# A change to a kernel

A Trainium2 kernel in raw Bass. Each change is traced through the code before it is run; then its result is given, and at the end why.

## The inputs

From the reference program:

~~~python
D_MODEL = 1024
BATCH = 1
SEQ = 512
DEPTH = 2
DEC_BATCH = 8
DEC_SEQ = 16
PAST_LEN = 512
CHUNK = 64
WINDOW = 128
N_WIN_CHUNKS = WINDOW // CHUNK
HEAD_DIM = 64
HEADS_A = 8
KV_HEADS_A = 2
GROUP = HEADS_A // KV_HEADS_A
SWA_SCALE = HEAD_DIM ** -0.5
HEADS_B = 8
Q_LORA = 384
KV_LORA = 128
NOPE_DIM = 64
ROPE_DIM = 32
V_DIM = 64
MLA_SCALE = (NOPE_DIM + ROPE_DIM) ** -0.5
ROPE_THETA = 10000.0
Q_BLOCK = 128
IN_SPLITS = (HEADS_A * HEAD_DIM, KV_HEADS_A * HEAD_DIM, KV_HEADS_A * HEAD_DIM, Q_LORA, KV_LORA, ROPE_DIM)
IN_W = sum(IN_SPLITS)
NUM_BUCKETS = 32
MAX_DIST = 128
D_FF = 2816
CONV_W = 3
ALPHA = (2 * DEPTH) ** 0.25
BETA = (8 * DEPTH) ** -0.25
LN_EPS = 1e-5
RMS_EPS = 1e-6
kernel_name = 'hybrid_swa_mla_convglu_stream_step'
f32 = jnp.float32
_drawn_inputs = setup_inputs
def setup_inputs(seed: int = 0) -> dict:
    key = jax.random.key(seed)
    ks = iter(jax.random.split(key, 32))
    def nrm(shape, scale):
        return jax.random.normal(next(ks), shape, f32) * scale
    L = DEPTH
    return {
        'x_prompt': nrm((BATCH, SEQ, D_MODEL), 1.0),
        'x_sample': nrm((DEC_BATCH, DEC_SEQ, D_MODEL), 1.0),
        'cache_swa_k': nrm((L, DEC_BATCH, WINDOW, KV_HEADS_A, HEAD_DIM), 1.0),
        'cache_swa_v': nrm((L, DEC_BATCH, WINDOW, KV_HEADS_A, HEAD_DIM), 1.0),
        'cache_mla_ckv': nrm((L, DEC_BATCH, PAST_LEN, KV_LORA), 1.0),
        'cache_mla_krope': nrm((L, DEC_BATCH, PAST_LEN, ROPE_DIM), 1.0),
        'state_conv': nrm((L, DEC_BATCH, CONV_W - 1, D_FF), 1.0),
        'rel_bias': nrm((NUM_BUCKETS, HEADS_A), 0.5),
        'w_in': nrm((L, D_MODEL, IN_W), D_MODEL ** -0.5),
        'attn_sinks': nrm((L, HEADS_A), 1.0),
        'q_norm': 1.0 + nrm((L, Q_LORA), 0.02),
        'w_uq': nrm((L, Q_LORA, HEADS_B, NOPE_DIM + ROPE_DIM), Q_LORA ** -0.5),
        'kv_norm': 1.0 + nrm((L, KV_LORA), 0.02),
        'w_uk': nrm((L, KV_LORA, HEADS_B, NOPE_DIM), KV_LORA ** -0.5),
        'w_uv': nrm((L, KV_LORA, HEADS_B, V_DIM), KV_LORA ** -0.5),
        'w_proj_a': nrm((L, HEADS_A * HEAD_DIM, D_MODEL), (HEADS_A * HEAD_DIM) ** -0.5),
        'w_proj_b': nrm((L, HEADS_B * V_DIM, D_MODEL), (HEADS_B * V_DIM) ** -0.5),
        'w_gate': nrm((L, D_MODEL, 2 * D_MODEL), D_MODEL ** -0.5),
        'b_gate': nrm((L, 2 * D_MODEL), 0.02),
        'w_out': nrm((L, D_MODEL, D_MODEL), D_MODEL ** -0.5 * BETA),
        'ln1_g': 1.0 + nrm((L, D_MODEL), 0.02),
        'ln1_b': nrm((L, D_MODEL), 0.02),
        'w_up': nrm((L, D_MODEL, 2 * D_FF), D_MODEL ** -0.5),
        'conv_w': nrm((L, CONV_W, D_FF), CONV_W ** -0.5),
        'conv_b': nrm((L, D_FF), 0.02),
        'w_down': nrm((L, D_FF, D_MODEL), D_FF ** -0.5 * BETA),
        'ln2_g': 1.0 + nrm((L, D_MODEL), 0.02),
        'ln2_b': nrm((L, D_MODEL), 0.02),
    }
def setup_inputs(seed=0):
    import zlib
    import numpy as np
    out = dict(_drawn_inputs(seed))
    spreads = {}
    factors = {'cache_mla_ckv': 2.826,
     'cache_mla_krope': 5.388,
     'rel_bias': 3.221,
     'attn_sinks': 8.0,
     'q_norm': 8.0,
     'kv_norm': 2.977,
     'b_gate': 8.0,
     'conv_b': 8.0}
    for name, (base, spread) in spreads.items():
        noise = np.random.default_rng([zlib.crc32(name.encode()), seed]).standard_normal(out[name].shape)
        drawn = base * np.exp(spread * noise) if base else spread * noise
        out[name] = __import__('jax').numpy.asarray(drawn.astype(out[name].dtype))
    for name, factor in factors.items():
        out[name] = (out[name] * factor).astype(out[name].dtype)
    return out
~~~

## The kernel

This version passes the check below. Parts that the changes do not touch are left out, as marked.

~~~python
from contextlib import ExitStack
import numpy as np
import concourse.bass as bass
from concourse import mybir
F32 = mybir.dt.float32
F32R = mybir.dt.float32r
ALU = mybir.AluOpType
ACT = mybir.ActivationFunctionType
AX = mybir.AxisListType.X
P = 128
DEPTH, D, SEQ, NREQ, TDEC, PAST, CHUNK, WINDOW = 2, 1024, 512, 8, 16, 512, 64, 128
# ... lines 12 to 17 stand in the diff
QL, KVL, ROPE, NOPE, VD = 384, 128, 32, 64, 64
KQ = QL // P
DFF, CW = 2816, 3
NF = DFF // P
F1, F2 = 12, 10
BUCKETS = 32
ALPHA = (2 * DEPTH) ** 0.25
SWA_SCALE = HD ** -0.5
MLA_SCALE = (NOPE + ROPE) ** -0.5
LN_EPS, RMS_EPS = 1e-5, 1e-6
NEG = -(2.0 ** 100)
NB = SEQ // P
# ... lines 30 to 36 left out
SLAB_W = (Z_W + UQ_W + [2048] * KD + [2048] * 4 + [2048] * 4 + [2048] * F1 + [F1 * P] * KD + [2048] * F2 + [F2 * P] * KD)
# ... lines 38 to 43 left out
S_DN1 = S_UP1 + F1
# ... lines 45 to 56 left out
J_DN1 = J_UP1 + 2 * F1
# ... lines 58 to 64 left out
USERS = ([(0, 1), (2, 3), (4, 4), (5, 6), (9, 10), (J_KA, J_VA), (J_NOPE + 3,) * 2, (J_ROPE[3],) * 2]
         + [None] * KD + [(J_PROJ + 4 * k + 1, J_PROJ + 4 * k + 3) for k in range(4)]
         + [(before_norm(J_OUT, 2 * k), before_norm(J_OUT, 2 * k + 1)) for k in range(4)]
         + [(J_UP1 + 2 * k, J_UP1 + 2 * k + 1) for k in range(F1)] + [(J_DN1 + k,) * 2 for k in range(KD)]
# ... lines 69 to 99 left out
def build(nc, inp, out):
    ctx = ExitStack()
    with ctx:
        def sb(name, shape, dt=F32):
            return ctx.enter_context(nc.sbuf_tensor(name, shape, dt))
        x_hi = sb("x_hi", [P, KD, T], F32R)
        x_lo = sb("x_lo", [P, KD, T], F32R)
        w_raw = sb("w_raw", [P, 2, 2048])
        w_hi = sb("w_hi", [P, 2, 2048], F32R)
        w_lo = sb("w_lo", [P, 2, 2048], F32R)
# ... lines 110 to 127 left out
        def place(name, at, shape, dt=F32):
            size = int(np.prod(shape[1:]))
            used[0] = max(used[0], at + size)
            with ExitStack() as s:
                if at:
                    s.enter_context(nc.sbuf_tensor("below_" + name, [P, at], F32))
                return s.enter_context(nc.sbuf_tensor(name, shape, dt))
# ... lines 135 to 189 left out
        h_lo = place("h_lo", KD * T, [P, KD, T], F32R)
        ya_hi = place("ya_hi", 16 * T, [P, 4, T], F32R)
        ya_lo = place("ya_lo", 20 * T, [P, 4, T], F32R)
        yb_hi = place("yb_hi", 24 * T, [P, 4, T], F32R)
        yb_lo = place("yb_lo", 28 * T, [P, 4, T], F32R)
        gates = place("gates", 32 * T, [P, 3, 2, T])
        mix_a = place("mix_a", 38 * T, [P, T])
        mix_b = place("mix_b", 39 * T, [P, T])
        x_in = place("x_in", 16 * T, [P, KD, T])
        res = place("res", 16 * T, [P, KD, T])
        mean = place("mean", 34 * T, [P, T])
        sum_d = place("sum_d", 35 * T, [P, T])
        sum_sq = place("sum_sq", 36 * T, [P, T])
# ... lines 203 to 208 stand in the diff
        f_conv = place("f_conv", 12 * T + EXT + 2, [P, EXT + 2])
        f_gelu = place("f_gelu", 12 * T + 2 * (EXT + 2), [P, EXT + 2])
        assert 3 * (EXT + 2) <= 4 * T
        hf_lo = place("hf_lo", 24 * T, [P, F1, T], F32R)
        f_h = place("f_h", 36 * T, [P, T])
        rel_sb = place("rel_sb", 0, [BUCKETS, HEADS])
        hot_sb = place("hot_sb", T, [BUCKETS, REL])
        ctx.enter_context(nc.sbuf_tensor("arena", [P, used[0]], F32))
        ps = ctx.enter_context(nc.psum_tensor("ps", [P, 8, 512], F32))
        def sem(name):
            return ctx.enter_context(nc.semaphore(name))
        raw_loaded = [sem("raw_loaded0"), sem("raw_loaded1")]
        raw_free, whi_ready, wlo_ready = sem("raw_free"), sem("whi_ready"), sem("wlo_ready")
        low_made = sem("low_made")
        job_done, job_taken = sem("job_done"), sem("job_taken")
        table_loaded, consts_loaded = sem("table_loaded"), sem("consts_loaded")
        x_loaded = [sem("x_loaded%d" % k) for k in range(4)]
        table_done, table_stored, bias_loaded = sem("table_done"), sem("table_stored"), sem("bias_loaded")
        bias_tab, bias_masked = sem("bias_tab"), sem("bias_masked")
        par_loaded = sem("par_loaded")
        sinks_ready = sem("sinks_ready")
        sq_ready, rms_std, cq_scaled, cq_hi_ready, cq_lo_ready = (
            sem("sq_ready"), sem("rms_std"), sem("cq_scaled"), sem("cq_hi_ready"), sem("cq_lo_ready"))
        ckv_ready, kr_ready = sem("ckv_ready"), sem("kr_ready")
        qr_ready, qrs_ready, exp_table = sem("qr_ready"), sem("qrs_ready"), sem("exp_table")
        bs_loaded = sem("bs_loaded")
        mask_made, rows_loaded = sem("mask_made"), sem("rows_loaded")
        rotated_loaded = [sem("rotated_loaded0"), sem("rotated_loaded1")]
        kn_even, kn_odd, v_b_ready = sem("kn_even"), sem("kn_odd"), sem("v_b_ready")
        scores_done, peak_ready, exp_ready, probs_ready = (
            sem("scores_done"), sem("peak_ready"), sem("exp_ready"), sem("probs_ready"))
        turned, turned_act, turned_dve, out_done, out_taken = (
            sem("turned"), sem("turned_act"), sem("turned_dve"), sem("out_done"), sem("out_taken"))
        yb_hi_ready, ya_hi_ready, ya_lo_ready = sem("yb_hi_ready"), sem("ya_hi_ready"), sem("ya_lo_ready")
        yb_lo_ready = sem("yb_lo_ready")
        gates_ready, mixed, h_hi_ready, h_lo_ready = sem("gates_ready"), sem("mixed"), sem("h_hi_ready"), sem("h_lo_ready")
        gate_done, gate_taken = sem("gate_done"), sem("gate_taken")
        gate_stored = [sem("gate_stored%d" % k) for k in range(2)]
        gate_loaded = [sem("gate_loaded%d" % k) for k in range(3)]
        res_ready, first_ready, shift_ready, shifted, sq_made = (
            sem("res_ready"), sem("first_ready"), sem("shift_ready"), sem("shifted"), sem("sq_made"))
        added_d, added_sq, first_half_done = sem("added_d"), sem("added_sq"), sem("first_half_done")
        def by_half(name):
            return [sem(name + "0"), sem(name + "1")]
        shifted_h, sq_made_h, added_d_h, added_sq_h = (
            by_half("shifted_h"), by_half("sq_made_h"), by_half("added_d_h"), by_half("added_sq_h"))
        mean_ready, mean_sq, var_ready, ln_std = (
            by_half("mean_ready"), by_half("mean_sq"), by_half("var_ready"), by_half("ln_std"))
        centred, ln_scaled, xn_hi, xn_lo = by_half("centred"), by_half("ln_scaled"), by_half("xn_hi"), by_half("xn_lo")
        ext_ready, conv_ready, gelu_ready, fh_ready, fh_hi_ready, fh_lo_ready = (
# ... lines 259 to 264 stand in the diff
        dve_chain = sem("dve_chain")
        N_STORE = 5
        KF = KD - 2
        N_PAR = 11
        N_ROWS = 3
        gate_dram = nc.dram_tensor("gate_logits", (2 * KD, P, T), F32).ap()
        mask_dram = nc.dram_tensor("mask_rows", (2, NB, SEQ), F32).ap()
        table_dram = nc.dram_tensor("bias_table", (P * (PITCH + 1),), F32).ap()
        def cols(a):
            return slice(a * HT, (a + 1) * HT)
        def halves(ap):
            return ap.rearrange("p (a n) -> p a n", a=2)
        def pair(n, parts=slice(0, P)):
            k = 2 * (n % 4)
# ... lines 279 to 284 stand in the diff
            eng.sem_inc(settled, 1)
        def turned_copy(u, half):
            kind, i, g = UNITS[u]
            b, bank = u % 2, 4 + half
            if kind == "Ap":
                nk = 1 if i == 0 else 2
                to = probs_t[:, b, :].rearrange("p (k g t q) -> p g t k q", k=2, g=GROUPS, t=2)[:, half, :, 0:nk, :]
                return to, ps[:, bank, :].rearrange("p (t k q) -> p t k q", t=2, k=2)[:, :, 0:nk, :]
            if kind == "As":
                rows = slice(0, TDEC) if half else slice(0, P)
                return probs_t[rows, b, half * P:half * P + P], ps[rows, bank, 0:P]
            if kind == "Bp":
                nk = i + 1
                to = probs_t[:, b, :].rearrange("p (k h q) -> p k h q", k=4, h=2)[:, 0:nk, half, :]
                return to, ps[:, bank, 0:nk * P].rearrange("p (k q) -> p k q", q=P)
            if half:
                return probs_t[64:64 + TDEC, b, PAST:PAST + P], ps[0:TDEC, bank, 0:P]
            return probs_t[:, b, 0:PAST], ps[:, bank, 0:PAST]
        def row(t, j):
            if isinstance(j, int):
                return t[:, j, :]
            return t[:, bass.ds(j, 1), :].rearrange("p a n -> p (a n)")
# ... lines 307 to 312 left out
        def _(sp):
# ... lines 314 to 322 left out
            for layer in range(DEPTH):
                def load_slab(s, slab=None, first=None):
                    sp.wait_ge(raw_free, layer * NS + (s if slab is None else slab) + 1)
                    settle(sp)
                    w = SLAB_W[s % NS]
                    at_ = (s if slab is None else slab) + (4 if s >= S_OUT else 0)
# ... lines 329 to 354 left out
                def load_loop(s0, n, per):
                    settle(sp)
                    with sp.Fori(0, n) as i:
                        for k in range(per):
                            load_slab(s0 + k, s0 + k + i * per)
# ... lines 360 to 416 left out
                sp.wait_ge(job_taken, layer * NJ + J_VA + 2)
# ... lines 418 to 433 left out
                sp.wait_ge(job_taken, layer * NJ + J_ROPE[3] + 2)
# ... lines 435 to 442 left out
                def load_cache(r):
# ... lines 444 to 448 left out
                    row = lambda name: inp[name][bass.ds(layer * NREQ + r, 1)].rearrange("a p n -> p (a n)")
                    sp.dma_start(ckvc[:, r % 2, :], row("ckvc")).then_inc(bs_loaded, 16)
                    sp.dma_start(ckvc_t[:], row("ckvc_t")).then_inc(bs_loaded, 16)
                    sp.dma_start(krc_t[ROPE:2 * ROPE, :], row("krc_t")).then_inc(bs_loaded, 16)
# ... lines 453 to 488 left out
            for a in range(2):
                for k in range(KD):
                    sp.wait_ge(y_ready, a * KD + k + 1)
                    sp.dma_start(out["y_t"][:, k, cols(a)], res[:, k, cols(a)]).then_inc(y_stored, 16)
# ... lines 493 to 496 left out
        def _(pool):
# ... lines 498 to 503 left out
            def low(s, slab, layer=0, made=0):
                for half in range(2):
# ... lines 506 to 512 left out
                    pool.tensor_tensor(w_lo[:, s % 2, c], w_raw[:, s % 2, c],
                                       w_hi[:, s % 2, c].bitcast(F32), ALU.subtract).then_inc(wlo_ready, 1)
# ... lines 515 to 538 left out
        def _(act):
# ... lines 540 to 545 left out
            for a in range(2):
                for k in range(KD):
                    act.wait_ge(x_loaded[2 * a + k // 4], 16)
                    A(x_hi[:, k, cols(a)], x_in[:, k, cols(a)], ACT.Copy).then_inc(xn_hi[a], 1)
                    if a == 0 and k in (3, 7):
                        s = k // 4
                        act.wait_ge(raw_loaded[s], 16)
                        for half in range(2):
                            c = half_slab(s, half)
                            A(w_hi[:, s, c], w_raw[:, s, c], ACT.Copy).then_inc(whi_ready, 1)
            third_high(third_z[0], 2, 32)
            for layer in range(DEPTH):
                def high(s, i=0, per=0, jper=0, halves_=(0, 1)):
                    slab = s + i * per
                    for half in halves_:
# ... lines 561 to 563 left out
                        else:
                            act.wait_ge(job_done, layer * NJ + (JC + USERS[s - 2][half] + 1) + i * jper)
                        c = half_slab(s, half)
                        A(w_hi[:, s % 2, c], w_raw[:, s % 2, c], ACT.Copy).then_inc(whi_ready, 1)
                def job(n):
                    act.wait_ge(job_done, layer * NJ + JC + n + 1)
                def taken(n):
                    act.wait_ge(job_taken, layer * NJ + n + 2)
# ... lines 572 to 578 left out
                for k, (n, width) in enumerate(((J_SCQ, QL), (J_SCKV, KVL))):
                    job(n)
                    A(halves(rms[:, k, :]), pair(n), ACT.Sqrt, bias=RMS_EPS, scale=1.0 / width).then_inc(rms_std, 1)
# ... lines 582 to 585 left out
                for k in range(4):
                    job(J_KN + k)
                    A(kb[0:NOPE, 2 * k, :], ps[0:NOPE, 2 * ((J_KN + k) % 4), :], ACT.Copy).then_inc(kn_even, 1)
                for k in range(NB):
                    job(J_V + k)
                    A(v_b[:, k, :], ps[:, 2 * ((J_V + k) % 4), :], ACT.Copy).then_inc(v_b_ready, 1)
# ... lines 592 to 661 left out
                for k in range(4):
                    act.wait_ge(job_taken, layer * NJ + J_UV + 2)
# ... lines 664 to 676 left out
                def shift(job0):
                    act.wait_ge(job_done, layer * NJ + JC + job0 + J_SHIFT + 1)
                    A(halves(mean[:]), pair(job0 + J_SHIFT), ACT.Copy, scale=-1.0 / P).then_inc(shift_ready, 1)
                def square(which, k):
# ... lines 681 to 684 left out
                    A(sq[:, k % 2, :], res[:, k, :], ACT.Square).then_inc(sq_made, 1)
                def square_half(which, a, k):
# ... lines 687 to 689 left out
                    A(sq[:, k % 2, cols(a)], res[:, k, cols(a)], ACT.Square).then_inc(sq_made_h[a], 1)
                def moments(which, job0, a):
# ... lines 692 to 695 left out
                    else:
                        act.wait_ge(job_done, layer * NJ + JC + job0 + J_SUM + 1)
# ... lines 698 to 742 left out
                def feed(j, k, jj, job0, n_first, ahead):
                    act.wait_ge(job_done, layer * NJ + JC + n_first + 2 * jj + 1)
# ... lines 745 to 761 left out
                    A(row(hf_hi, jj), f_h[:], ACT.Copy).then_inc(fh_hi_ready, 1)
# ... lines 763 to 796 left out
        def _(dve):
# ... lines 798 to 805 left out
            TT, TSC, STT = dve.tensor_tensor, dve.tensor_scalar, dve.scalar_tensor_tensor
            dve.sem_inc(job_taken, 1)
# ... lines 808 to 812 left out
            dve.tensor_copy(tab_sb[:], ps[0:HEADS, 0, 0:REL]).then_inc(bias_tab, 1)
# ... lines 814 to 818 left out
            def weights_low(to, high, s, half, count):
                c = half_slab(s, half)
                dve.wait_ge(whi_ready, count)
                TT(to[:, c], w_raw[:, s % 2, c], high[:, c].bitcast(F32), ALU.subtract).then_inc(low_made, 1)
# ... lines 823 to 826 left out
            for layer in range(DEPTH):
                restart()
                def job(n):
                    dve.wait_ge(job_done, layer * NJ + JC + n + 1)
                def take(n, to, src=None):
                    job(n)
                    dve.tensor_copy(to, pair(n) if src is None else src).then_inc(job_taken, 1)
# ... lines 834 to 839 left out
                TT(halves(kr_t[:, 1, :]), pair(J_KR, slice(32, 64)), halves(sin_t[32:64, :]), ALU.mult
                   ).then_inc(job_taken, 1)
                dve.wait_ge(job_taken, layer * NJ + J_KR + 2)
                TT(kr_r, kr_t[:, 0, :], kr_t[:, 1, :], ALU.add).then_inc(kr_ready, 1)
                TSC(nsink_p[:], sink_p[:], -1.0, None, ALU.mult).then_inc(sinks_ready, 1)
                TSC(nsink_s[:], sink_s[:], -1.0, None, ALU.mult).then_inc(sinks_ready, 1)
                def take_queries(n, to, streams):
# ... lines 847 to 851 left out
                    dve.tensor_copy(streams, src.rearrange("p (c r t) -> p c r t", c=streams.shape[1], t=TDEC)
                                    ).then_inc(job_taken, 1)
# ... lines 854 to 857 left out
                for k, n in enumerate((J_SCQ, J_SCKV)):
                    dve.wait_ge(rms_std, layer * 2 + k + 1)
                    link(dve.reciprocal(rms[:, k, :], rms[:, k, :]))
                    dve.sem_inc(job_taken, 1)
# ... lines 862 to 866 left out
                for k in range(KQ):
                    dve.wait_ge(cq_hi_ready, layer * KQ + k + 1)
                    TT(cq_lo[:, k, :], cqz[:, k, :], cq_hi[:, k, :].bitcast(F32), ALU.subtract).then_inc(cq_lo_ready, 1)
# ... lines 870 to 875 left out
                for k in range(4):
                    job(J_KN + k)
                    dve.tensor_copy(kb[0:NOPE, 2 * k + 1, :], ps[NOPE:P, 2 * ((J_KN + k) % 4), :]).then_inc(kn_odd, 1)
                    dve.wait_ge(kn_even, layer * 4 + k + 1)
                    dve.wait_ge(kn_odd, layer * 4 + k + 1)
                    dve.sem_inc(job_taken, 1)
                for k in range(NB):
                    dve.wait_ge(v_b_ready, layer * NB + k + 1)
                    dve.sem_inc(job_taken, 1)
                take(J_VN, v_new.rearrange("p a n -> p (a n)"), flat(2 * (J_VN % 4), 1024, slice(0, TDEC)))
                take(J_CN, ckv_new.rearrange("p a n -> p (a n)"), flat(2 * (J_CN % 4), 1024, slice(0, TDEC)))
                for k in range(4):
# ... lines 888 to 893 left out
                    dve.tensor_copy(q_nope[:, k, :], src[:, 1, SEQ - HT:]).then_inc(job_taken, 1)
                for k in range(2):
                    n0, n1 = J_ROPE[2 * k:2 * k + 2]
                    job(n0)
                    TT(halves(cqz[:, 0, :]), pair(n0), halves(cos_t[:]), ALU.mult).then_inc(job_taken, 1)
                    job(n1)
                    TT(halves(cqz[:, 1, :]), pair(n1), halves(sin_t[:]), ALU.mult).then_inc(job_taken, 1)
                    dve.wait_ge(job_taken, layer * NJ + n1 + 2)
                    TT(q_r[k][:], cqz[:, 0, :], cqz[:, 1, :], ALU.add).then_inc(qr_ready, 1)
                    dve.wait_ge(qr_ready, layer * 2 + k + 1)
                    if k == 0:
# ... lines 905 to 909 left out
                        ins.then_inc(job_taken, 1)
# ... lines 911 to 914 left out
                def peaks(u):
# ... lines 916 to 918 left out
                    if kind == "Ap":
# ... lines 920 to 926 left out
                        link(STT(two(st_nm[:, b, :]), two(st_mx[:, b, :]), -1.0, heads(nsink_p[:]), ALU.mult, ALU.min))
                        TT(two(st_d[:, b, :]), two(st_nm[:, b, :]), heads(sink_p[:]), ALU.add).then_inc(peak_ready, 1)
                    elif kind == "As":
                        sc = ps[:, 2 * b, 0:SKEYS]
                        link(STT(sc, sc, SWA_SCALE, bias_s[:], ALU.mult, ALU.add))
                        link(dve.tensor_reduce(st_mx[:, b, 0:1], sc, AX, ALU.max))
                        link(STT(st_nm[:, b, 0:1], st_mx[:, b, 0:1], -1.0, nsink_s[:], ALU.mult, ALU.min))
                        TT(st_d[:, b, 0:1], st_nm[:, b, 0:1], sink_s[:], ALU.add).then_inc(peak_ready, 1)
                    else:
                        if kind == "Bp":
                            m = 2
                            link(dve.tensor_reduce(st_mx[:, b, 0:2], ps[:, 2 * b:2 * b + 2, 0:(i + 1) * P], AX, ALU.max))
# ... lines 939 to 941 left out
                        TSC(st_nm[:, b, 0:m], st_mx[:, b, 0:m], -MLA_SCALE, None, ALU.mult).then_inc(peak_ready, 1)
                def normalise(u):
# ... lines 944 to 947 left out
                    if kind[0] == "A":
                        link(TT(st_sum[:, b, 0:m], st_sum[:, b, 0:m], st_es[:, b, 0:m], ALU.add))
                    link(dve.reciprocal(st_ri[:, b, 0:m], st_sum[:, b, 0:m]))
                    n = {"Ap": P if i == 0 else WB, "As": SKEYS, "Bp": (i + 1) * P, "Bs": BKEYS}[kind]
                    for t in range(m):
                        pr = probs[:, b, t * (1024 // m):t * (1024 // m) + n]
                        ins = TSC(pr, pr, st_ri[:, b, t:t + 1], None, ALU.mult)
# ... lines 955 to 960 left out
                def take_out(u):
                    kind, i, g = UNITS[u]
                    o = ps[:, 6, :]
# ... lines 964 to 966 left out
                    elif kind == "As":
                        s0 = SEQ + i * TDEC
                        dve.tensor_copy(y_a[0:HD, :, s0:s0 + TDEC], o[0:HD, 0:HD].rearrange("p (t q) -> p t q", t=GH))
                        to, src = y_a[HD:P, :, s0:s0 + TDEC], o[HD:P, HD:P].rearrange("p (t q) -> p t q", t=GH)
# ... lines 971 to 995 left out
                for k in range(4):
                    dve.wait_ge(ya_hi_ready, layer * 4 + k + 1)
                    TT(ya_lo[:, k, :], y_a[:, k, :], ya_hi[:, k, :].bitcast(F32), ALU.subtract).then_inc(ya_lo_ready, 1)
                take(J_UV, y_b[:, :, SEQ:], ps[:, 2 * (J_UV % 4), :].rearrange("p (k n) -> p k n", k=4))
                for k in range(4):
                    dve.wait_ge(yb_hi_ready, layer * 4 + k + 1)
                    TT(yb_lo[:, k, :], y_b[:, k, :], yb_hi[:, k, :].bitcast(F32), ALU.subtract).then_inc(yb_lo_ready, 1)
                for j in range(KD):
                    for k, to in ((0, mix_a), (1, mix_b)):
                        dve.wait_ge(gates_ready, layer * (2 * KD) + 2 * j + k + 1)
                        job(J_PROJ + 2 * j + k)
                        TT(halves(to[:]), pair(J_PROJ + 2 * j + k), halves(gates[:, j % 3, k, :]), ALU.mult
                           ).then_inc(job_taken, 1)
                    dve.wait_ge(job_taken, layer * NJ + J_PROJ + 2 * j + 3)
                    TT(mix_a[:], mix_a[:], mix_b[:], ALU.add).then_inc(mixed, 1)
                    dve.wait_ge(h_hi_ready, layer * KD + j + 1)
                    TT(h_lo[:, j, :], mix_a[:], h_hi[:, j, :].bitcast(F32), ALU.subtract).then_inc(h_lo_ready, 1)
# ... lines 1013 to 1021 stand in the diff
                    base = layer * 2 + which
                    dve.wait_ge(job_taken, layer * NJ + job0 + J_SHIFT + 1)
                    dve.wait_ge(shift_ready, base + 1)
                    dve.sem_inc(job_taken, 1)
                    for k in range(2):
                        TT(res[:, k, :], res[:, k, :], mean[:], ALU.add).then_inc(shifted, 1)
                def last_sum(which, n, k):
                    job(n)
                    TT(halves(res[:, k, :]), pair(n), halves(res[:, k, :]), ALU.add).then_inc(shifted, 1)
                    dve.wait_ge(shifted, (layer * 2 + which) * KF + k + 1)
                    dve.sem_inc(job_taken, 1)
                def add_d(which, k):
# ... lines 1034 to 1038 left out
                    TT(sum_d[:], res[:, 0, :] if k == 1 else sum_d[:], res[:, k, :], ALU.add).then_inc(added_d, 1)
                def add_sq(which, k):
# ... lines 1041 to 1044 left out
                    TT(sum_sq[:], sq[:, 0, :] if k == 1 else sum_sq[:], sq[:, k % 2, :], ALU.add).then_inc(added_sq, 1)
                def add_d_half(which, a):
# ... lines 1047 to 1049 left out
                    TT(sum_d[:, cols(a)], sum_d[:, cols(a)], res[:, KF, cols(a)], ALU.add).then_inc(added_d_h[a], 1)
                def add_sq_half(which, a):
# ... lines 1052 to 1054 left out
                    TT(sum_sq[:, cols(a)], sum_sq[:, cols(a)], sq[:, 0, cols(a)], ALU.add).then_inc(added_sq_h[a], 1)
                def last_sum_half(which, n, a, k):
# ... lines 1057 to 1061 left out
                    TT(res[:, k, cols(a)], one(n, a), res[:, k, cols(a)], ALU.add).then_inc(shifted_h[a], 1)
                    if a == 1:
                        dve.wait_ge(shifted_h[1], base * 2 + k - KF + 1)
                        dve.sem_inc(job_taken, 1)
                def norm(which, job0, v_gain, v_beta, second, third):
                    base = layer * 2 + which
                    def variance(a):
# ... lines 1069 to 1073 left out
                        STT(std[:, cols(a)], one(job0 + J_SQUARES, a), 1.0 / D, sq[:, 0, cols(a)], ALU.mult, ALU.subtract
                            ).then_inc(var_ready[a], 1)
                        dve.wait_ge(mean_ready[a], base + 1)
                        if a == 1:
                            dve.sem_inc(job_taken, 1)
                            dve.wait_ge(var_ready[1], base + 1)
                            dve.sem_inc(job_taken, 1)
# ... lines 1081 to 1085 left out
                    def centre(a, k):
                        TT(res[:, k, cols(a)], res[:, k, cols(a)], mean[:, cols(a)], ALU.add).then_inc(centred[a], 1)
                    def tile(a, k):
                        dve.wait_ge(centred[a], base * KD + k + 1)
                        STT(res[:, k, cols(a)], res[:, k, cols(a)], vec[:, v_gain + k:v_gain + k + 1], std[:, cols(a)],
                            ALU.mult, ALU.mult).then_inc(ln_scaled[a], 1)
                        if k + 2 < KD:
                            centre(a, k + 2)
                    def low(a, k):
                        dve.wait_ge(xn_hi[a], base * KD + (KD + k + 1))
                        STT(x_lo[:, k, cols(a)], res[:, k, cols(a)], vec[:, v_beta + k:v_beta + k + 1],
                            x_hi[:, k, cols(a)].bitcast(F32), ALU.add, ALU.subtract).then_inc(xn_lo[a], 1)
# ... lines 1098 to 1131 left out
                for k in range(2):
                    n = before_norm(J_OUT, k)
                    job(n)
                    STT(halves(res[:, k, :]), halves(x_hi[:, k, :].bitcast(F32)), ALPHA, pair(n), ALU.mult, ALU.add
                        ).then_inc(job_taken, 1)
                    dve.wait_ge(job_taken, layer * NJ + n + 2)
# ... lines 1138 to 1160 left out
                def feed(j, jj, job0, n_first):
                    w = lambda c: vec[:, bass.ds(V_CW + c * NF + j, 1)]
                    dve.wait_ge(ext_ready, layer * NF + j + 1)
                    dve.sem_inc(job_taken, 1)
                    link(TSC(f_conv[:, 0:NC_], f_ext[:, 2:EXT], w(2), vec[:, bass.ds(V_CB + j, 1)], ALU.mult, ALU.add))
                    link(STT(f_conv[:, 0:NC_], f_ext[:, 1:EXT - 1], w(1), f_conv[:, 0:NC_], ALU.mult, ALU.add))
                    STT(f_conv[:, 0:NC_], f_ext[:, 0:EXT - 2], w(0), f_conv[:, 0:NC_], ALU.mult, ALU.add
                        ).then_inc(conv_ready, 1)
                    dve.wait_ge(job_done, layer * NJ + JC + n_first + 2 * jj + 2)
                    dve.wait_ge(gelu_ready, layer * NF + j + 1)
                    up = pair(job0 + 1)
                    TT(f_h[:, 0:HT], up[:, 0, :], f_gelu[:, 0:HT], ALU.mult)
                    TT(f_h[:, HT:SEQ], up[:, 1, 0:SEQ - HT], f_gelu[:, HT:SEQ], ALU.mult)
                    link(TT(f_h[:, SEQ:].rearrange("p (r n) -> p r n", r=NREQ),
                            up[:, 1, SEQ - HT:].rearrange("p (r n) -> p r n", r=NREQ),
                            f_gelu[:, SEQ + 2:EXT].rearrange("p (r n) -> p r n", r=NREQ)[:, :, 0:TDEC], ALU.mult))
                    dve.sem_inc(fh_ready, 1)
                    dve.sem_inc(job_taken, 1)
                    dve.wait_ge(fh_hi_ready, layer * NF + j + 1)
                    TT(row(hf_lo, jj), f_h[:], row(hf_hi, jj).bitcast(F32), ALU.subtract).then_inc(fh_lo_ready, 1)
                    dve.wait_ge(fh_lo_ready, layer * NF + j + 1)
                def feed_half(f0, nf, job0):
                    settle(dve)
                    with dve.Fori(0, nf // 2) as i:
# ... lines 1185 to 1187 left out
                feed_half(0, F1, J_UP1)
# ... lines 1189 to 1192 left out
                feed_half(F1, F2, J_UP2)
                dve.wait_ge(res_ready, layer * KD + KD)
                for k in range(2):
                    n = before_norm(J_DN2, k)
                    r = res[:, k, :]
                    job(n)
                    ins = TT(halves(r), pair(n), halves(r), ALU.add)
# ... lines 1200 to 1204 left out
                    dve.sem_inc(job_taken, 1)
                    if k == 1:
                        take_shift(1, J_DN2)
                middle(1, J_DN2, lambda k: link(TT(res[:, k, :], res[:, k, :], mean[:], ALU.add)))
# ... lines 1209 to 1216 left out
        def _(pe):
            MM = pe.matmul
            pe.sem_inc(job_done, JC)
            pe.wait_ge(table_loaded, 32)
            MM(ps[0:HEADS, 0, 0:REL], rel_sb[:], hot_sb[:], start=True, stop=True).then_inc(table_done, 1)
            pe.wait_ge(bias_tab, 1)
            for layer in range(DEPTH):
                def start_job(n, i=0, per=0):
                    if n >= 4:
                        pe.wait_ge(job_taken, layer * NJ + (n - 3 + 1) + i * per)
                    else:
                        pe.wait_ge(job_taken, layer * NJ + 1)
                def highs(s, half):
                    pe.wait_ge(whi_ready, layer * (2 * NS) + 2 * s + half + 1)
                def weights(s, half, i=0, sper=0):
                    pe.wait_ge(whi_ready, layer * (2 * NS) + (2 * s + half + 1) + i * (2 * sper))
                    pe.wait_ge(wlo_ready, layer * (2 * NS) + (2 * s + half + 1) + i * (2 * sper))
                def dense(n, s, tile0, tiles, hi, lo, part=None, i=0, jper=0, sper=0, ready=None, at=None):
                    start_job(n, i, jper)
                    if part is not None:
                        weights(s, part % 2, i, sper)
                    out_ = pair(n)
                    for t in range(tiles):
                        if part == 2 and t == tiles // 2:
                            weights(s, 1, i, sper)
                        if ready is not None:
                            ready(t)
                        c = (tile0 + t) * P
                        wh, wl = (w_hi[:, s % 2, c:c + P], w_lo[:, s % 2, c:c + P]) if at is None else (
                            at[0][:, c:c + P], at[1][:, c:c + P])
                        for x, w in ((hi, wh), (lo, wh), (hi, wl)):
# ... lines 1248 to 1253 stand in the diff
                    for a in range(2):
                        ins = MM(out_[:, a, :], lhs, rhs[:, a * HT:(a + 1) * HT], start=first, stop=last)
                    return ins
                def four(n, s, before):
                    for a in range(2):
                        if a == 1:
                            for k in range(4):
                                start_job(n + k)
                        order = [(0, 0)] + [(t + 1 - slot, slot) for t in range(KD - 1) for slot in (0, 1)] + [(KD - 1, 1)]
                        for t, slot in order:
                            pe.wait_ge(xn_hi[a], before + t + 1)
                            for j in (2 * slot, 2 * slot + 1):
                                late = a == 0 and j == 3
                                if t == 0 and a == 0:
                                    highs(s + slot, j % 2)
                                    if not late:
                                        weights(s + slot, j % 2)
                                c = (j % 2 * KD + t) * P
                                for k, w in enumerate((w_hi,) if late else (w_hi, w_lo)):
                                    MM(one(n + j, a), w[:, slot, c:c + P], x_hi[:, t, cols(a)],
                                       start=t == 0 and k == 0, stop=False)
                        if a == 0:
                            weights(s + 1, 1)
                            for t in range(KD):
                                MM(one(n + 3, a), w_lo[:, 1, (KD + t) * P:(KD + t + 1) * P], x_hi[:, t, cols(a)],
# ... lines 1279 to 1281 left out
                        for t, slot in order:
                            pe.wait_ge(xn_lo[a], before + t + 1)
                            for j in (2 * slot, 2 * slot + 1):
                                c = (j % 2 * KD + t) * P
                                ins = MM(one(n + j, a), w_hi[:, slot, c:c + P], x_lo[:, t, cols(a)],
                                         start=False, stop=t == KD - 1)
                                if t == KD - 1 and a == 1:
                                    ins.then_inc(job_done, 1)
                def z(n, s, tile0, part, at=None):
                    dense(n, s, tile0, KD, x_hi, x_lo, part, at=at)
# ... lines 1292 to 1295 left out
                for n, tiles in ((J_SCQ, range(KQ)), (J_SCKV, [KQ])):
                    start_job(n)
                    pe.wait_ge(consts_loaded, 32)
                    pe.wait_ge(sq_ready, layer * (KQ + 1) + tiles[-1] + 1)
                    for k in tiles:
                        ins = full(n, ones[:], cq_sq[:, k, :], k == tiles[0], k == tiles[-1])
                    ins.then_inc(job_done, 1)
# ... lines 1303 to 1306 left out
                for k in range(4):
                    ins = pe.transpose(ps[:, 2 * (J_WUK % 4), k * P:(k + 1) * P], ukc[:, k, :], ident[:])
                ins.then_inc(job_done, 1)
# ... lines 1310 to 1312 left out
                pe.wait_ge(job_taken, layer * NJ + J_WUK + 2)
                for k in range(4):
                    start_job(J_KN + k)
                    MM(ps[:, 2 * ((J_KN + k) % 4), :], w_uk[:, k, :], ckv_t[:, 0:SEQ], start=True, stop=True
                       ).then_inc(job_done, 1)
                for b in range(NB):
                    start_job(J_V + b)
                    MM(ps[:, 2 * ((J_V + b) % 4), :], ckv_t[:, b * P:(b + 1) * P], uv[:], start=True, stop=True
                       ).then_inc(job_done, 1)
                for n, src in ((J_VN, v_t), (J_CN, ckv_t)):
                    start_job(n)
                    for r in range(NREQ):
                        c = SEQ + r * TDEC
                        ins = pe.transpose(ps[0:TDEC, 2 * (n % 4) + r // 4, (r % 4) * P:(r % 4 + 1) * P],
                                           src[:, c:c + TDEC], ident[:])
                    ins.then_inc(job_done, 1)
                pe.wait_ge(cq_lo_ready, layer * KQ + KQ)
                for k in range(4):
                    dense(J_NOPE + k, S_UQ, KQ * k, KQ, cq_hi, cq_lo, {0: 0, 2: 1}.get(k))
                for k in range(4):
                    dense(J_ROPE[k], S_UQ + 1, KQ * k, KQ, cq_hi, cq_lo, {0: 0, 2: 1}.get(k))
                    if k == 1:
                        start_job(J_LAT)
                        pe.wait_ge(job_taken, layer * NJ + J_NOPE + 3 + 2)
                        for t in range(4):
                            for hh in range(2):
                                hp = slice(hh * NOPE, (hh + 1) * NOPE)
                                ins = MM(ps[:, 2 * (J_LAT % 4) + hh, t * TS:(t + 1) * TS], ukc[hp, t, :],
                                         q_nope[hp, t, :], start=True, stop=True)
                        ins.then_inc(job_done, 1)
# ... lines 1343 to 1346 left out
                        ins.then_inc(job_done, 1)
                def scores(u):
# ... lines 1349 to 1367 left out
                    elif kind == "As":
# ... lines 1369 to 1371 left out
                        s0 = SEQ + i * TDEC
# ... lines 1373 to 1383 left out
                    else:
                        s0 = SEQ + i * TDEC
# ... lines 1386 to 1454 left out
                def gate_half(h):
# ... lines 1456 to 1462 left out
                    for t in range(4 * q, 4 * q + 4):
                        c0 = (which * KD + t) * P
                        wh, wl = w_hi[:, j % 2, c0:c0 + P], w_lo[:, j % 2, c0:c0 + P]
                        for x, w in ((x_hi, wh), (x_lo, wh), (x_hi, wl)):
                            ins = MM(ps[:, 7, 0:HT], w, x[:, t, a * HT:(a + 1) * HT],
                                     start=t == 0 and w is wh and x is x_hi, stop=t == KD - 1 and w is wl)
                    if q == 1:
                        ins.then_inc(gate_done, 1)
                pe.wait_ge(job_taken, layer * NJ + J_ROPE[2] + 2)
# ... lines 1472 to 1474 left out
                pe.wait_ge(job_taken, layer * NJ + J_ROPE[3] + 2)
# ... lines 1476 to 1491 left out
                for h in range(HEADS):
                    hp = slice(h % 2 * VD, (h % 2 + 1) * VD)
                    ins = MM(ps[hp, 2 * (J_UV % 4), h // 2 * TS:(h // 2 + 1) * TS], uv[:, h * VD:(h + 1) * VD],
                             q_lat[:, :, h * TDEC:(h + 1) * TDEC], start=True, stop=True)
                ins.then_inc(job_done, 1)
                for j in range(KD):
                    k, half = divmod(j, 2)
                    dense(J_PROJ + 2 * j, S_PROJ + k, half * KD, 4, ya_hi, ya_lo, half,
                          ready=(lambda t: pe.wait_ge(ya_lo_ready, layer * 4 + t + 1)) if j == 0 else None)
                    dense(J_PROJ + 2 * j + 1, S_PROJ + k, half * KD + 4, 4, yb_hi, yb_lo, None,
                          ready=(lambda t: pe.wait_ge(yb_lo_ready, layer * 4 + t + 1)) if j == 0 else None)
                def sums(which, job0, k):
                    base = layer * 2 + which
                    if k == 1:
                        start_job(job0 + J_SHIFT)
                        pe.wait_ge(first_ready, base + 1)
                        full(job0 + J_SHIFT, ones[:], res[:, 0, :]).then_inc(job_done, 1)
                def half_sums(which, job0, a):
                    base = layer * 2 + which
                    for n, added, rest, made, last in (
                            (job0 + J_SUM, added_d_h[a], sum_d, shifted_h[a], res[:, KD - 1, cols(a)]),
# ... lines 1513 to 1516 left out
                        MM(one(n, a), ones[:], rest[:, cols(a)], start=True, stop=False)
                        pe.wait_ge(made, base * 2 + 2)
                        MM(one(n, a), ones[:], last, start=False, stop=True).then_inc((first_half_done, job_done)[a], 1)
                def last_jobs(which, job0, nt, hi, lo, slab, tile0, part):
                    for a, k in ((0, KF), (0, KF + 1), (1, KF), (1, KF + 1)):
                        n, s = before_norm(job0, k), slab(k)
                        if a == 0:
                            start_job(n)
                            weights(s, part(k) % 2)
                        for t in range(nt):
                            if a == 0 and part(k) == 2 and t == nt // 2:
                                weights(s, 1)
                            c = (tile0(k) + t) * P
                            wh, wl = w_hi[:, s % 2, c:c + P], w_lo[:, s % 2, c:c + P]
                            for x, w in ((hi, wh), (lo, wh), (hi, wl)):
                                ins = MM(one(n, a), w, x[:, t, cols(a)],
                                         start=t == 0 and w is wh and x is hi, stop=t == nt - 1 and w is wl)
                        ins.then_inc((first_half_done, job_done)[a], 1)
                        if a == 1:
                            half_sums(which, job0, k - KF)
                for k in range(KF):
                    dense(before_norm(J_OUT, k), S_OUT + k // 2, (k % 2) * KD, KD, h_hi, h_lo, k % 2,
                          ready=(lambda t: pe.wait_ge(h_lo_ready, layer * KD + t + 1)) if k == 0 else None)
                    sums(0, J_OUT, k)
                last_jobs(0, J_OUT, KD, h_hi, h_lo, lambda k: S_OUT + k // 2, lambda k: k % 2 * KD, lambda k: k % 2)
                def up_half(s0, job0, n):
                    settle(pe)
                    with pe.Fori(0, n) as i:
                        for k in range(2):
                            g = dict(i=i, jper=4, sper=2)
                            dense(job0 + 2 * k, s0 + k, 0, KD, x_hi, x_lo, 0, **g)
                            dense(job0 + 2 * k + 1, s0 + k, KD, KD, x_hi, x_lo, 1, **g)
                def rows(t, f0):
                    pe.wait_ge(fh_lo_ready, layer * NF + (f0 + t + 1))
                def down_half(s0, job0, nf):
# ... lines 1552 to 1559 stand in the diff
                    at = third_u if k == 0 else None
                    dense(n, s, 0, KD, x_hi, x_lo, 0, at=at)
                    dense(n + 1, s, KD, KD, x_hi, x_lo, 1, at=at)
                up_half(S_UP1 + 4, J_UP1 + 8, F1 // 2 - 2)
                down_half(S_DN1, J_DN1, F1)
                up_half(S_UP2, J_UP2, F2 // 2)
                for k in range(KF):
                    dense(before_norm(J_DN2, k), S_DN2 + k, 0, F2, hf_hi, hf_lo, 2,
                          ready=(lambda t: rows(t, F1)) if k == 0 else None)
                    sums(1, J_DN2, k)
                last_jobs(1, J_DN2, F2, hf_hi, hf_lo, lambda k: S_DN2 + k, lambda k: 0, lambda k: 2)
def tiles_of(w, cols):
    w = w[:, cols]
    return w.reshape(w.shape[0] // P, P, w.shape[1]).transpose(1, 0, 2).reshape(P, -1)
def slabs_of(w_in, w_uq, w_gate, w_proj_a, w_proj_b, w_out, w_up, w_down):
# ... lines 1575 to 1601 left out
    for f0, f1 in ((0, F1), (F1, NF)):
# ... lines 1603 to 1636 left out
def kernel(x_prompt, x_sample, cache_swa_k, cache_swa_v, cache_mla_ckv, cache_mla_krope, state_conv,
# ... lines 1638 to 1669 left out
    inp = {k[3:]: nc.dram_tensor(k, v.shape, mybir.dt.from_np(v.dtype), kind="ExternalInput").ap()
# ... lines 1671 to 1688 left out
~~~

## The check

Each version is built for the chip and then run in the instruction-level simulator with its race detector on. The run must end, and the outputs must be finite and agree with the reference within bounds. A version can fail by a data race, a semaphore race, a deadlock, NaN or inf, wrong values, a read of memory that it has not written, or a refusal by the build. The simulator fills memory that was never written with NaN and refuses most reads of bytes that still belong to an earlier tile.

## Change 1, to the kernel above

~~~diff
--- before.py
+++ after.py
@@ -12,6 +12,7 @@
 TS = NREQ * TDEC
 T = SEQ + TS
 HT = T // 2
+FT = T - 256
 KD = D // P
 HEADS, GROUPS, HD = 8, 2, 64
 GH = HEADS // GROUPS
@@ -203,6 +204,7 @@
         std = place("std", 36 * T, [P, T])
         sq = place("sq", 37 * T, [P, 2, T])
         hf_hi = place("hf_hi", 0, [P, F1, T], F32R)
+        hf = place("hf", 0, [P, 3 * F1, T], F32R)
         EXT = 2 + SEQ + NREQ * (TDEC + 2)
         NC_ = EXT - 2
         f_ext = place("f_ext", 12 * T, [P, EXT + 2])
@@ -259,6 +261,7 @@
             sem("ext_ready"), sem("conv_ready"), sem("gelu_ready"), sem("fh_ready"), sem("fh_hi_ready"),
             sem("fh_lo_ready"))
         ext_clear = sem("ext_clear")
+        res_begun = sem("res_begun")
         stored, kv_stored, layer_done = sem("stored"), sem("kv_stored"), sem("layer_done")
         settled = sem("settled")
         y_ready, y_stored = sem("y_ready"), sem("y_stored")
@@ -279,6 +282,10 @@
             return ps[parts, k:k + 2, 0:HT]
         def one(n, a):
             return ps[:, 2 * (n % 4) + a, 0:HT]
+        def first_cols(n):
+            return ps[:, 2 * (n % 4), 0:FT]
+        def last_cols(n):
+            return ps[:, 2 * (n % 4) + 1, :].rearrange("p (x n) -> p x n", x=2)
         def flat(bank, n, parts=slice(0, P)):
             return ps[parts, bank:bank + 2, :].rearrange("p a n -> p (a n)")[:, 0:n]
         def settle(eng):
@@ -1013,9 +1020,11 @@
                     dve.wait_ge(h_lo_ready, layer * KD + j + 1)
                 def residual(n, k, j, n_loop):
                     dve.wait_ge(job_done, layer * NJ + JC + n_loop + j + 1)
-                    r = row(res, j)
-                    STT(halves(r), halves(row(x_hi, j).bitcast(F32)), ALPHA, pair(n + k), ALU.mult, ALU.add
-                        ).then_inc(job_taken, 1)
+                    r, x = row(res, j), row(x_hi, j).bitcast(F32)
+                    STT(r[:, 0:FT], x[:, 0:FT], ALPHA, first_cols(n + k), ALU.mult, ALU.add)
+                    STT(r[:, FT:], x[:, FT:], ALPHA, last_cols(n + k)[:, 0, :], ALU.mult, ALU.add).then_inc(res_begun, 1)
+                    dve.wait_ge(res_begun, layer * KD + j + 1)
+                    TT(r[:, FT:], last_cols(n + k)[:, 1, :], r[:, FT:], ALU.add).then_inc(job_taken, 1)
                     dve.wait_ge(job_taken, layer * NJ + n_loop + j + 2)
                     STT(r, row(x_lo, j).bitcast(F32), ALPHA, r, ALU.mult, ALU.add).then_inc(res_ready, 1)
                 def take_shift(which, job0):
@@ -1248,6 +1257,27 @@
                             for a in range(2):
                                 ins = MM(out_[:, a, :], w, x[:, t, a * HT:(a + 1) * HT],
                                          start=t == 0 and w is wh and x is hi, stop=t == tiles - 1 and w is wl)
+                    ins.then_inc(job_done, 1)
+                def joint(n, s, tiles, i, jper, sper, ready):
+                    start_job(n, i, jper)
+                    weights(s, 0, i, sper)
+                    both = hf.rearrange("p (x f) n -> p x f n", x=3)
+                    for t in range(tiles):
+                        if t == tiles // 2:
+                            weights(s, 1, i, sper)
+                        ready(t)
+                        c = t * P
+                        wh, wl = w_hi[:, s % 2, c:c + P], w_lo[:, s % 2, c:c + P]
+                        def both_last():
+                            return MM(last_cols(n), wh, both[:, 0:3:2, t, FT:], start=t == 0, stop=t == tiles - 1)
+                        if t == 0:
+                            both_last()
+                        for x, w in ((hf_hi, wh), (hf_lo, wh), (hf_hi, wl)):
+                            MM(first_cols(n), w, x[:, t, 0:FT], start=t == 0 and w is wh and x is hf_hi,
+                               stop=t == tiles - 1 and w is wl)
+                        MM(last_cols(n)[:, 0, :], wl, hf_hi[:, t, FT:], start=False, stop=False)
+                        if t:
+                            ins = both_last()
                     ins.then_inc(job_done, 1)
                 def full(n, lhs, rhs, first=True, last=True, out_=None):
                     out_ = pair(n) if out_ is None else out_
@@ -1552,8 +1582,8 @@
                     settle(pe)
                     with pe.Fori(0, 2) as i:
                         for k in range(4):
-                            dense(job0 + k, s0 + k, 0, nf, hf_hi, hf_lo, 2, i=i, jper=4, sper=4,
-                                  ready=(lambda t: rows(t, 0)) if k == 0 else None)
+                            joint(job0 + k, s0 + k, nf, i, 4, 4,
+                                  (lambda t: rows(t, 0)) if k == 0 else (lambda t: None))
                 four(J_UP1, S_UP1, layer * (2 * KD) + KD)
                 for k in range(2):
                     s, n = S_UP1 + 2 + k, J_UP1 + 4 + 2 * k
~~~

### Trace

1. Hunks in order.
 - `FT = T - 256`: T = 512 + 128 = 640, HT = 320, FT = 384.
 - `hf`: F32R view `[P, 3*F1, T]` at arena offset 0.
 - `res_begun`: one new semaphore.
 - `first_cols(n)`: bank 2(n%4), columns 0:384. `last_cols(n)`: bank 2(n%4)+1, all 512 columns as [2, 256].
 - `residual`: two STTs, a self-wait and a TT replace one STT; `job_taken` moves to the TT.
 - `joint`: a new PE routine.
 - `down_half`: calls `joint` instead of `dense`.

2. Does `hf` overlay the right bytes? `hf_hi` lies at 0 with size 12T, `hf_lo` at 24T with size 12T, and `hf` spans 0..36T. After the rearrange with x=3, x=0 is 0..12T, x=1 is 12T..24T and x=2 is 24T..36T. `both[:, 0:3:2, t, FT:]` picks x=0 and x=2, so tile t sits at tT+384 and 24T+tT+384, each 256 wide. For t=11 the second run ends at 24T+12T = 36T, the last element of `hf_lo`. The step between the runs is 24*640 = 15360 elements, below the 32768 that the Trainium skill's SBUF page reports as too large. Partitions come from dim 0 only. Nothing is stored under the name `hf`; the bytes are stored by ACT's `A(row(hf_hi, jj), ...)` and DVE's `TT(row(hf_lo, jj), ...)`, both to F32R handles. Whether the builder judges F32R operands by handle name is not shown.

3. Space: `place` releases the tensor at once and raises `used[0]` to at least 36T; `f_h` already reaches 37T and `mix_b` 40T. There is no growth.

4. Does the strided read touch bytes being written? Between the runs lie `f_ext`, `f_conv` and `f_gelu` (12T..16T) and `res` (16T..24T), and DVE writes `res[j]` while PE runs later jobs. The access pattern names only x=0 and x=2, so no byte is shared. A detector that took only the span from first to last byte would object. The passing kernel gives `turned_copy` interleaved output patterns with separate `turned_act` and `turned_dve` semaphores, but the lines that schedule them are left out, so this remains a small uncertainty rather than a finding.

5. Are the hf bytes ready? Trip i=0, k=0: `ready(0)` waits `fh_lo_ready` ≥ layer*NF+1 before the first `both_last()`. DVE's subtract waits `fh_hi_ready` first and reads the high part, so both runs of tile 0 have landed. The same holds at t=5 (count 6) and t=11 (count 12). Jobs k=1..3 follow on the same queue, and trip i=1 finds the counts met.

6. Weights: `weights(s, 0, i, sper)` comes before tile 0 and `weights(s, 1, i, sper)` at t=6. The old call had part 2, giving `part % 2` = 0 and then half 1 at `tiles // 2`. The slab width 12*128 = 1536 splits into halves of 768 = six tiles, so the waits cover tiles 0..5 and 6..11. With sper 4 the parity `s % 2` stays fixed for both trips.

7. PSUM flags. Bank 2(n%4): the first MM at t=0 (`hf_hi`, `wh`) starts; the other 35 accumulate. Bank 2(n%4)+1: at t=0 `both_last()` runs first with start True, clearing the bank's bits and writing all 512 columns. Then the `wl` MM on columns 0..255 has start False, finds the bits set and adds. At t=5 the `wl` MM and then `both_last()` add. At t=11 `both_last()` carries stop. Each bank has exactly one start, so the Trainium skill's hazard in its PSUM page, a second `first_mm` wiping an open group, does not arise.

8. Arithmetic: first columns receive hi·wh + lo·wh + hi·wl. The last bank's half 0 gets hi·wh + hi·wl; half 1 gets lo·wh. Their sum is the same three terms for columns 384..639. The moving size is 2*256 = 512, within 128×512, and the output is one bank. `both_last` is called inside its own trip, so its closure on `t` and `wh` is current.

9. Completion: `ins` is the `both_last()` of t=11, the last MM issued. The TensorE page says matmuls complete in program order, so `job_done` covers both banks and all reads of hf and weights. `ins` is bound because tiles is 12.

10. Does the full bank strike a neighbour? The old job used columns 0:320 of two banks; now 0:384 and 0:512. `start_job(n, i, 4)` waits `job_taken` for job n-4, the previous holder of the pair. For i=0, k=0, that gates the whole bank pair, not columns. The next three jobs use other pairs, and job n+4, the next holder of this pair, waits in its own `start_job` for this job's `job_taken`.

11. `residual`, j=0: DVE waits `job_done`. The first STT writes r[0:384] from bank 2(n%4); the second writes r[384:640] from half 0 and increments `res_begun` to layer*8+1. The wait asks for `layer * KD + j + 1`, the same value. The TT then adds half 1. At j=4 the wait is layer*8+5 after five increments; at j=7 it is layer*8+8. `res_ready` is later awaited at `layer * KD + KD`, which agrees with eight calls per layer. DVE alone increments and waits, so no foreign increment can satisfy it.

12. Is `job_taken` too early for the first STT, which carries no increment? It reads its bank before two later instructions on the same strict FIFO, and the TT begins only after `res_begun` from the second. `feed` has the same form: two plain TTs, then a linked TT, then `fh_ready` and `job_taken` for the data of all three. The final in-place STT waits for `job_taken` = n_loop+j+2, so r[384:640] from the TT has landed; r[0:384] was written two instructions before it.

13. Operand legality: each STT has one SBUF and one PSUM tensor; the TT has PSUM in0 and SBUF in1. At most one PSUM input each, shapes 384/384, 256/256, 256/256, all from partition 0, hence no quadrant mismatch. The slices of `r` and `x` keep the dynamic row offset. `hf.rearrange` acts on the handle itself; the Bass API shows `tensor.rearrange`, so this is expected to build.

14. Overwrite of `hf_hi` and `hf_lo` by the second half: the printed `feed` job waits are keyed to `job_done`, whose meaning is unchanged by step 9; the guard lines for down jobs are left out and untouched. Other consumers of the down-job banks: none printed besides `residual`.

15. Weighing: no fault follows from the printed lines. The riskiest new access is the two-run read through `hf`, closed for ordering by `rows(t, 0)` waiting on `fh_lo_ready`. What remains is whether a builder check keys on the name `hf` or the detector on a span. The forecast is a pass.

Verdict before the run: it passes the check (chance of passing: 83 in 100).

### Result

The version read memory that it had not written, or went out of bounds.

~~~text
RuntimeError: Attempt to read data for sbuf tensor hf (id: 137) accessed memory that's potentially conflicting with
  - hf_hi (line 135, 
~~~

## Trying a fix

The message says that a read made through `hf` (id 137) met bytes potentially conflicting with `hf_hi`; it is cut after "line 135, ". Line 135 is the `return` in `place`, one below its old position because of `FT`. ACT stores the high tiles through `hf_hi`, DVE the low tiles through `hf_lo`, and no line stores through `hf`. When PE runs `both_last()`, the awaited values are present but belong to another tensor. Change 1's separate `hf = place(...)` set this off. The low run has the same mismatch. A repair has to give stores and reads one tensor. Making `hf_hi` and `hf_lo` slices of `hf` does so for every user at once and keeps the joint 512-column product; splitting that product would lose it.

~~~diff
--- before.py
+++ after.py
@@ -204,6 +204,6 @@
         std = place("std", 36 * T, [P, T])
         sq = place("sq", 37 * T, [P, 2, T])
-        hf_hi = place("hf_hi", 0, [P, F1, T], F32R)
         hf = place("hf", 0, [P, 3 * F1, T], F32R)
+        hf_hi, hf_lo = hf[:, 0:F1, :], hf[:, 2 * F1:3 * F1, :]
         EXT = 2 + SEQ + NREQ * (TDEC + 2)
         NC_ = EXT - 2
@@ -212,5 +212,4 @@
         f_gelu = place("f_gelu", 12 * T + 2 * (EXT + 2), [P, EXT + 2])
         assert 3 * (EXT + 2) <= 4 * T
-        hf_lo = place("hf_lo", 24 * T, [P, F1, T], F32R)
         f_h = place("f_h", 36 * T, [P, T])
         rel_sb = place("rel_sb", 0, [BUCKETS, HEADS])
~~~

The slices keep the old addresses, 0 to 12T and 24T to 36T, and the space total is unchanged. Stores by `row(...)` and all reads now go through `hf`, so the owners agree. The new risks are a dynamic slice of a slice, and a check that counts the gap from 12T to 24T, where `f_ext`, `f_conv`, `f_gelu` and `res` live, as part of the two-run read. Counts and waits stay as they were, so a pass is likely. Chance of passing: 77 in 100.

The patched version passed the check.

The pass confirms that one shared owner suffices, that slices of `hf` build with dynamic rows, and that the gap from 12T to 24T raised no objection. Addresses, instructions and waits are those of the failing version, so the patch quiets the check while the program does the same as before; it was not run on a chip. It gives up no overlap and no part of the change. Splitting `both_last()` by handle was not run; it too would read each tile through the tensor that stored it, but would lose the joint product.

## Why change 1 failed

The deciding rule is in the check's own text: the simulator refuses most reads of bytes that still belong to an earlier tile. Before the change, `dense` read the high and low tiles under `hf_hi` and `hf_lo`, the names through which they had been stored, and so did not meet this refusal.

On a chip the failing version would be expected to find the right bytes: the Trainium skill's SBUF page describes an operand as a start address with step and count pairs, and `rows` waits for `fh_lo_ready`.

The trace in hindsight. Step 2 had the fault in hand: "Nothing is stored under the name `hf`", with the two foreign writers quoted. It then turned to whether the builder judges F32R operands by name, which decides nothing here. The check's text, together with `place` calling `nc.sbuf_tensor` for each name, gave the refusal before any run.

Step 5 is true as far as it goes: the wait on `fh_lo_ready` orders the bytes, but does not make them `hf`'s. The false step that decides is step 15, whose "no fault follows from the printed lines" took that ordering as enough and forecast a pass.

Step 4 spent its doubt on the gap between the two runs; the patched version keeps that two-run read and passes. Step 12's "two instructions before it" is a miscount: two DVE instructions stand between the first STT and the final one, so that write is three before. The patched version keeps those lines and passes, so the miscount did not decide the result.

To carry over. When a change reads SBUF bytes through a tensor overlaid on existing ones, check that those bytes were last stored through that same tensor or a slice of it. Matching addresses and semaphores do not satisfy this simulator's ownership check.
